# A change to a kernel

A Trainium2 kernel in raw Bass. Each change is traced through the code before it is run; then its result is given, and at the end why.

## The inputs

From the reference program:

~~~python
D_MODEL = 1024
BATCH = 1
SEQ = 512
DEPTH = 1
HEAD_DIM = 64
A_Q_HEADS = 8
A_KV_HEADS = 2
A_WINDOW = 128
B_GROUPS = ((128, 1), (512, 4), (2048, 16))
B_HEADS_PER_GROUP = 8
A_WIDTH = A_Q_HEADS * HEAD_DIM
B_WIDTH = B_HEADS_PER_GROUP * HEAD_DIM
N_BRANCHES = 2
N_BUCKETS = 32
MAX_DISTANCE = 1024
REL_HEADS = A_Q_HEADS + len(B_GROUPS) * B_HEADS_PER_GROUP
PROJ_SIZES = (A_WIDTH, A_KV_HEADS * HEAD_DIM, A_KV_HEADS * HEAD_DIM,
              len(B_GROUPS) * B_WIDTH, len(B_GROUPS) * B_WIDTH, len(B_GROUPS) * B_WIDTH,
              A_WIDTH, B_WIDTH, N_BRANCHES * D_MODEL)
IN_WIDTH = sum(PROJ_SIZES)
EPS = 1e-6
NEG_INF = -1e30
DEPTH_2 = 2
D_MIX = D_MODEL
A_HEADS = 4
A_WIDTH_2 = A_HEADS * HEAD_DIM
A_CHUNK = 128
B_HEADS = 8
B_DK = 64
B_DV = 64
B_WIDTH_2 = B_HEADS * B_DV
B_CONV = 4
B_CHUNK = 64
C_HEADS = 4
C_DK = 32
C_DV = 64
C_KEY = C_HEADS * C_DK
C_WIDTH = C_HEADS * C_DV
C_RANK = 16
C_TAU = 16.0
C_CHUNK = 64
D_FF = 2816
EPS_2 = 1e-5
def setup_inputs(seed=0):
    out = dict(first_inputs(seed))
    for name, value in second_inputs(seed + 1).items():
        if name != "x":
            out[name + "_2"] = value
    return out
def setup_inputs(seed=0):
    import zlib
    import numpy as np
    out = dict(_drawn_inputs(seed))
    spreads = {}
    factors = {'norm_gain': 8.0,
     'q_norm_a': 8.0,
     'k_norm_a': 8.0,
     'q_norm_b': 8.0,
     'k_norm_b': 8.0,
     'sink_a': 8.0,
     'b_merge': 8.0,
     'sgu_ln_g_2': 8.0,
     'sgu_ln_b_2': 58.326,
     'sgu_b_2': 3.52,
     'gdn_norm_g_2': 2.719,
     'gla_gate_up_2': 3.661,
     'gla_gate_b_2': 8.0,
     'gla_norm_g_2': 5.053}
    for name, (base, spread) in spreads.items():
        noise = np.random.default_rng([zlib.crc32(name.encode()), seed]).standard_normal(out[name].shape)
        drawn = base * np.exp(spread * noise) if base else spread * noise
        out[name] = jnp.asarray(drawn.astype(out[name].dtype))
    for name, factor in factors.items():
        out[name] = (out[name] * factor).astype(out[name].dtype)
    return out
~~~

## The kernel

This version passes the check below. Parts that the changes do not touch are left out, as marked.

~~~python
from contextlib import ExitStack
import numpy as np
import concourse.bass as bass
from concourse import mybir
F32 = mybir.dt.float32
F32R = mybir.dt.float32r
ALU = mybir.AluOpType
ACT = mybir.ActivationFunctionType
AXX = mybir.AxisListType.X
P = 128
TOK = 512
D = 1024
KT = D // P
# ... lines 14 to 21 left out
PAIRS = 4
# ... lines 23 to 35 left out
K1 = 1024
VIEW = (1, 1, 4, 4)
# ... lines 38 to 43 left out
MERGE0 = GATE0 + 4
BASE = MERGE0 + 12 + 4
TILES = 2 * MERGE0
UNITS = 128
# ... lines 48 to 55 left out
    return ("v" if r == 1 else "qk"[t], p)
def q_slot(n):
    return n % 4
def k_slot(n):
# ... lines 60 to 65 stand in the diff
def v_tile(n):
    return max(j for j in range(2 * PROJ) if tile_kind(j) == ("v", 0 if n < 4 else n - n % 2))
def slots():
    steps = [(6, 7), (8, 9), (10, 11)] + [(12 + 3 * i, 13 + 3 * i, 14 + 3 * i) for i in range(13)]
    share, last = {}, {0: -5, 1: -5, 2: -4, 3: -3, 4: -2, 5: -1}
    for n, tiles in enumerate(steps):
        size = [(j, 0.53 if tile_kind(j)[0] == "v" else 1.0) for j in tiles for _ in range(48 if tile_kind(j)[0] == "v" else 24)]
        total = sum(w for _, w in size)
# ... lines 74 to 84 left out
SLOTS = UNITS // 2
# ... lines 86 to 91 left out
P1_QN, P1_SINK, P1_BM = 8, 12, 16
# ... lines 93 to 103 left out
    for g, (mid, step) in enumerate(((255, 1), (255, 1), (127, 1), (127, 4))):
# ... lines 105 to 108 left out
def const_columns():
    at, parts = {}, []
    n = 0
    def put(name, a):
        nonlocal n
        a = np.asarray(a, np.float32).reshape(P, -1)
        at[name] = (n, a.shape[1])
        parts.append(a)
        n += a.shape[1]
    r = np.arange(P)
    put("ident", np.eye(P))
    put("head_mean", (r[:, None] // 64 == r[None, :] // 64) / 64.0)
    put("feat_mean", np.full((P, P), 1.0 / D))
    i, j = r[:, None] % CH, np.arange(CH)[None, :]
    put("eye64", i == j)
    put("upper64", i <= j)
    put("strict64", i < j)
    put("low1", (i == j + 1) & (j % 2 == 0))
    put("upT1", (j == i + 1) & (i % 2 == 0))
    for s in (2, 4, 8, 16, 32):
# ... lines 129 to 136 stand in the diff
    seln = np.zeros((P, 2, PAIRS))
    for base in (0, 32):
        for h in range(8):
            seln[base + h, h % 2, h // 2] = 1
    put("seln", seln)
    return at, np.concatenate(parts, 1)
CONST_AT, CONSTS = const_columns()
NC = CONSTS.shape[1]
# ... lines 145 to 150 left out
SIGNALS = {
    "mean_matrix_set": "1 / D is written",
    "apart_pe": "nobody waits for these three: such an increment stands between a wait and",
# ... lines 154 to 223 left out
    "h_tile": "a tile of h",
# ... lines 225 to 238 left out
    "tile_done": "the first tile of a chunk of the first block is in PSUM",
    "tile_copied": "a tile of q, k, v or a gate is in SBUF",
    "gate_silu": "silu of the gates",
    "att_scores": "scores",
    "att_logits": "with bias, and their minimum (they are negated)",
    "att_probs": "exp and its sum",
    "att_probs_t": "transposed in PSUM",
    "att_probs_sb": "and in SBUF",
# ... lines 247 to 256 stand in the diff
    "y_gated": "gated",
    "y_hi": "hi part",
    "y_lo": "lo part",
    "merge_gate": "sigmoid of a chunk's first tile",
    "merge_step": "gated branches, and their sum",
    "merge_hi": "hi part of the sum",
    "merge_lo": "lo part",
    "x1_hi": "hi part of the block's outcome",
# ... lines 265 to 288 left out
def program(nc, stream, pk, sg, consts, bias_consts, rel, p1, x_in, out):
    with ExitStack() as ctx:
        bias_dram_t = nc.dram_tensor("bias_rows", (4, 8, 512), F32)
# ... lines 292 to 294 left out
        def sb(name, kb, shape, dt=F32):
            return nc.alloc_sbuf_tensor_at(name, shape, dt, offset=OFS + int(kb * K1))
# ... lines 297 to 353 left out
        cols = sb("cols", 206.25, [P, 8])
        exp_root = cols[:, 7:8]
        ps = nc.alloc_psum_tensor("ps", [P, 8, TOK], F32)
# ... lines 357 to 363 left out
        kg = sb("kg", 104, [P, 4, TOK])
        vg = sb("vg", 112, [P, 4, TOK])
        bias_wide = sb("btw", 120, [P, 8, 384])
        group_out = sb("og", 132, [P, 4, 4, TOK])
        logits = sb("lg", 164, [P, 2, 384])
        probs = sb("pb", 167, [P, 3, 384])
        probs_t = sb("pt", 171.5, [P, 2, 384])
        neg_max = sb("nmc", 174.5, [P, 4, 32])
        prob_sum = sb("lc", 175, [P, 4, 32])
        bsq = sb("bsq", 175.5, [P, 6, TOK])
        bias_near = sb("bt1", 187.5, [P, 8, P])
        bias_far = sb("bt2", 191.5, [P, 8, P])
        params1 = sb("pk1", 206.5, [P, 32])
        mean_matrix = sb("fm", 128, [P, P])
        bias_cst = sb("c2", 132, [P, 2048])
# ... lines 379 to 391 stand in the diff
            a, w = CONST_AT[name]
            return const[:, a:a + w]
        sel = C("sel").rearrange("p (a b) -> p a b", a=PAIRS)
        seln = C("seln").rearrange("p (a b) -> p a b", a=2)
        head_mean2 = C("head_mean").rearrange("p (b i) -> p b i", b=2)[:, :, 0]
        def bc(v, n=NCH):
            return v.unsqueeze(1).to_broadcast([P, n, v.shape[1]])
# ... lines 399 to 403 left out
        evac = [sem("evac0"), sem("evac1")]
# ... lines 405 to 433 left out
                    mm = nc.tensor.matmul(ps[64 * b:64 * b + 64, bank, m * P:(m + 1) * P], ncol[:, 1, c:c + 1].to_broadcast([P, 64]), C("ident"), start=True, stop=True)
# ... lines 435 to 466 left out
                pe.sem_inc(s["apart_pe"], 1)
# ... lines 468 to 490 left out
                pe.sem_inc(s["apart_pe"], 1)
# ... lines 492 to 496 left out
                pe.sem_inc(s["apart_pe"], 1)
# ... lines 498 to 524 left out
                pe.sem_inc(s["apart_pe"], 1)
# ... lines 526 to 545 left out
        def in_products_act(l, act, round_chunk):
            ac = nc.scalar
            into = {IN_AU: (au, ACT.Gelu_apprx_tanh), IN_AV: (av, ACT.Gelu_apprx_tanh), IN_CR: (cr, ACT.Silu)}
            for j in range(IN_Z):
# ... lines 550 to 552 left out
                if j in into:
                    dst, fn = into[j]
                    if j == IN_AV:
                        src = ps[:, 2 * p:2 * p + 2, :].rearrange("p a (b c) -> p (a b) c", b=2)
                    else:
                        src = ps[:, 2 * p:2 * p + 2, :]
# ... lines 559 to 613 left out
        def in_products_dve(l, dve, rest_chunk):
            ve = nc.vector
            a0 = l * 16
            for j in range(IN_Z):
# ... lines 618 to 620 left out
                banks = ps[:, 2 * p:2 * p + 2, :]
# ... lines 622 to 705 left out
        def spatial_sums(l, dve):
            ve = nc.vector
            g0 = l * 16
# ... lines 709 to 715 left out
        def spatial_norm(l, dve):
            ve = nc.vector
            g0 = l * 16
# ... lines 719 to 756 left out
                    pe.sem_inc(s["apart_pe"], 1)
# ... lines 758 to 760 left out
                    pe.sem_inc(s["apart_pe"], 1)
# ... lines 762 to 777 left out
                pe.sem_inc(s["apart_pe"], 1)
# ... lines 779 to 806 left out
            pe.sem_inc(s["apart_pe"], 1)
# ... lines 808 to 814 left out
            pe.sem_inc(s["apart_pe"], 1)
            by_token(vT, 1, V_BANK[1])
            pe.wait_ge(evac[1], n_evac(l, 1, OFF_IN) + IN_Z // 2 + 1)
            pe.sem_inc(s["apart_pe"], 1)
# ... lines 819 to 822 left out
                pe.sem_inc(s["apart_pe"], 1)
# ... lines 824 to 828 left out
            pe.sem_inc(s["apart_pe"], 1)
# ... lines 830 to 833 left out
                    pe.sem_inc(s["apart_pe"], 1)
# ... lines 835 to 844 left out
                    pe.sem_inc(s["apart_pe"], 1)
# ... lines 846 to 857 left out
            pe.sem_inc(s["apart_pe"], 1)
# ... lines 859 to 873 left out
                pe.sem_inc(s["apart_pe"], 1)
# ... lines 875 to 879 left out
                    pe.sem_inc(s["apart_pe"], 1)
# ... lines 881 to 884 left out
                pe.sem_inc(s["apart_pe"], 1)
# ... lines 886 to 891 left out
        def mixer_act(l, act, round_chunk):
# ... lines 893 to 901 left out
            def gate(j):
# ... lines 903 to 953 left out
        def mixer_pool(l, pool):
            gp = nc.gpsimd
# ... lines 956 to 1074 left out
        def tiled(v, r):
            return view(v, r) if r == 4 else v.rearrange("p (a l) -> p a l", l=P)
        def back(v):
            return v.rearrange("p (a l) -> p a l", l=P)[:, :, ::-1]
# ... lines 1079 to 1098 left out
        def block1_pool(pool):
            gp = nc.gpsimd
# ... lines 1101 to 1109 left out
            def toeplitz(g, dst, m):
                src = bass.AP(bias_dram_t, g * 8 * 512, [[1, P], [512, 8], [1, m]])
# ... lines 1112 to 1115 left out
            for n in range(2, MERGE0 + 2):
                rest(pool, n, n % 2)
                if n == 8:
                    pool.wait_ge(s["att_logits"], 32)
                    toeplitz(1, bias_wide, 384).then_inc(s["bias_wide"], 16)
            for pr in range(PAIRS):
                pool.wait_ge(s["y_weighted"], 4 * pr + 4)
                gp.tensor_tensor(group_out[:, 1, pr, :], group_out[:, 1, pr, :], group_out[:, 2, pr, :], ALU.add).then_inc(s["y_sum"], 1)
                pool.wait_ge(s["y_sum"], 2 * pr + 1)
                gp.tensor_tensor(group_out[:, 1, pr, :], group_out[:, 1, pr, :], group_out[:, 3, pr, :], ALU.add).then_inc(s["y_sum"], 1)
                for b in range(2):
                    k = 2 * pr + b
                    pool.wait_ge(s["y_hi"], k + 1)
# ... lines 1129 to 1135 stand in the diff
        X_SLOT = (0, 1, 3, 5)
        def block1_act(act, round_chunk):
            ac = nc.scalar
            def first_chunk(p):
                act.wait_ge(landed[p], 16)
                ac.activation(wh[:, p, :], raw[:, p, :], ACT.Copy).then_inc(s["chunk_hi"], 1)
# ... lines 1142 to 1149 left out
            ac.activation(bsq[:, 2, :], ps[:, 5, :], ACT.Sqrt, bias=eps_col("eps_l2")).then_inc(s["rms_x"], 1)
            first_chunk(1)
            for k in range(KT):
                act.wait_ge(s["h_tile"], k + 1)
                ac.activation(xh[:, k, :], h_new[:, k % 4, :], ACT.Copy).then_inc(s["h_tile_hi"], 1)
            def copy_out(j):
                c, t = divmod(j, 2)
                kind, a = tile_kind(j)
                act.wait_ge(s["chunk_used"] if t else s["tile_done"], c + 1)
                src = ps[:, j % 2, :]
# ... lines 1160 to 1166 left out
                else:
# ... lines 1168 to 1170 left out
                    if kind == "q":
                        ac.activation(back(bsq[:, m % 2, :]), tiled(src, r), ACT.Square).then_inc(s["qk_square"], 1)
                        ac.activation(back(qg[:, q_slot(a), :]), tiled(src, r), ACT.Copy).then_inc(s["tile_copied"], 1)
                    else:
                        ac.activation(own(bsq[:, m % 2, :], r), view(src, r), ACT.Square).then_inc(s["qk_square"], 1)
                        ac.activation(own(kg[:, k_slot(a), :], r), view(src, r), ACT.Copy).then_inc(s["tile_copied"], 1)
            def root(m):
# ... lines 1178 to 1180 left out
                ac.activation(bsq[:, 2 + m % 2, :], ps[:, norm_bank(m), :], ACT.Sqrt, bias=eps_col("eps_l2")).then_inc(s["qk_std"], 1)
            for q in range(-2, SLOTS + 3):
# ... lines 1183 to 1185 left out
                if q == -1:
                    root(0)
                    root(1)
                if q >= 5 and q % 4 == 1:
# ... lines 1190 to 1195 stand in the diff
                        w = P * len(key_tiles(g, i))
                        c = i * 8 + h
                        act.wait_ge(s["att_logits"], u + 1)
                        if u >= 3:
                            act.wait_ge(s["att_probs_t"], u - 2)
                        ac.activation(probs[:, u % 3, 0:w], logits[:, u % 2, 0:w], ACT.Exp, scale=-1.0, bias=neg_max[:, g, c:c + 1],
                                      accum_out=prob_sum[:, g, c:c + 1]).then_inc(s["att_probs"], 1)
                if q >= 0 and q in NORM_AT:
                    root(NORM_AT.index(q))
# ... lines 1205 to 1244 stand in the diff
                for t in range(2):
                    k = 2 * j + t
                    ac.activation(xh[:, k, :], x[:, k, :], ACT.Copy).then_inc(s["x1_hi"], 1)
                round_chunk(n + 2, p)
                n += 1
        def out_pair(act, n):
            g = ORDER[n // 4]
            act.wait_ge(s["att_values"], 8 * n + 8)
            nc.scalar.activation(tiled(group_out[:, g, n % 4, :], VIEW[g]), back(ps[:, 7, :]), ACT.Copy).then_inc(s["att_out"], 1)
        def block1_dve(dve, rest_chunk):
# ... lines 1255 to 1257 left out
            ve.tensor_scalar(cols[:, 3:4], params1[:, P1_QN:P1_QN + 1], -0.125, None, ALU.mult).then_inc(s["columns_negated"], 1)
            ve.tensor_scalar(cols[:, 4:5], params1[:, P1_QN + 2:P1_QN + 3], -0.125, None, ALU.mult).then_inc(s["columns_negated"], 1)
            ve.tensor_scalar(cols[:, 5:6], params1[:, P1_SINK:P1_SINK + 1], -1.0, None, ALU.mult).then_inc(s["columns_negated"], 1)
            dve.wait_ge(s["rms_x"], 1)
            ve.reciprocal(bsq[:, 4, :], bsq[:, 2, :]).then_inc(s["rrms_x"], 1)
            dve.wait_ge(s["rrms_x"], 1)
            for k in range(KT):
                if k >= 4:
                    dve.wait_ge(s["h_tile_lo"], k - 3)
                ve.scalar_tensor_tensor(out=h_new[:, k % 4, :], in0=x[:, k, :], scalar=params1[:, k:k + 1], in1=bsq[:, 4, :], op0=ALU.mult, op1=ALU.mult).then_inc(s["h_tile"], 1)
# ... lines 1268 to 1275 left out
            def normed(m):
                kind, a = tile_kind(QK[m])
# ... lines 1278 to 1280 left out
                dst = qg[:, q_slot(a), :] if kind == "q" else kg[:, k_slot(a), :]
# ... lines 1282 to 1290 left out
            for q in range(SLOTS + 1):
                if q >= 1:
                    for v in (2 * q - 2, 2 * q - 1):
# ... lines 1294 to 1298 left out
                        ve.tensor_copy(probs_t[:, v % 2, 0:w], ps[:, probs_bank(v), 0:w]).then_inc(s["att_probs_sb"], 1)
                if q < SLOTS:
# ... lines 1301 to 1308 left out
                    for u in (2 * q, 2 * q + 1):
# ... lines 1310 to 1313 left out
                        if u >= 2:
                            dve.wait_ge(s["att_probs"], u - 1)
                        ve.tensor_tensor_reduce(out=logits[:, u % 2, 0:w], in0=ps[:, 4 + u % 2, 0:w], in1=bias_of(g, h, i), scale=1.0, scalar=3e38,
                                                op0=ALU.add, op1=ALU.min, accum_out=neg_max[:, g, c:c + 1]).then_inc(s["att_logits"], 1)
                if q - 1 >= 0 and q - 1 in NORM_AT:
                    m = NORM_AT.index(q - 1)
# ... lines 1320 to 1380 stand in the diff
                ve.tensor_tensor(x[:, 2 * j:2 * j + 2, :], x[:, 2 * j:2 * j + 2, :], ps[:, 2 * p:2 * p + 2, :], ALU.add).then_inc(evac[p], 1)
                rest_chunk(n + 2, p)
                n += 1
        def block1_pe(pe):
# ... lines 1385 to 1395 left out
            def begin(n):
                pe.wait_ge(s["chunk_lo"], n + 1)
                if n >= MERGE0 + 2:
                    pe.wait_ge(evac[n % 2], (n - MERGE0) // 2)
            def features(n, kk, rh, rl, dst, w0, width, block):
                p = n % 2
                steps = [(w, r, k) for k in range(kk) for w, r in ((wh, rh), (wh, rl), (wl, rh))]
                for m, (w, r, k) in enumerate(steps):
                    mm = te.matmul(dst, w[:, p, w0 + k * block:w0 + k * block + P], r(k), start=(m == 0), stop=(m == len(steps) - 1))
                return mm
# ... lines 1406 to 1413 left out
                            mm.then_inc(s["chunk_used"] if t else s["tile_done"], 1)
# ... lines 1415 to 1418 left out
            def h_tiles():
                for j in range(2, TILES):
                    c, t = divmod(j, 2)
                    p = c % 2
                    kind, a = tile_kind(j)
# ... lines 1424 to 1426 left out
                    if j - 2 in QK:
                        pe.wait_ge(s["qk_square"], QK.index(j - 2) + 1)
                    if kind == "v":
                        w, r = VW[ORDER[a // 4]], VIEW[ORDER[a // 4]]
                        for tt in (2 * t, 2 * t + 1):
                            dst = ps[:, j % 2, w * (tt % 2):w * (tt % 2) + w]
                            for k in range(KT):
                                for m, (x_, w_) in enumerate(((xh, wh), (xl, wh), (xh, wl))):
                                    mm = te.matmul(dst, tokens(x_[:, k, :], r, tt), w_[:, p, k * w:(k + 1) * w], start=(k == 0 and m == 0), stop=(k == KT - 1 and m == 2))
                                    end = tt % 2 == 1 and k == KT - 1 and m == 2
                                    if end:
                                        mm.then_inc(s["chunk_used"] if t else s["tile_done"], 1)
                                    yield end
                    else:
                        for k in range(KT):
                            for m, (w_, x_) in enumerate(((wh, xh), (wh, xl), (wl, xh))):
                                mm = te.matmul(ps[:, j % 2, :], w_[:, p, 256 * k + P * t:256 * k + P * t + P], x_[:, k, :], start=(k == 0 and m == 0), stop=(k == KT - 1 and m == 2))
                                end = k == KT - 1 and m == 2
                                if end:
                                    mm.then_inc(s["chunk_used"] if t else s["tile_done"], 1)
                                yield end
            def head_mean(m):
                pe.wait_ge(s["qk_square"], m + 1)
# ... lines 1450 to 1455 stand in the diff
                while not next(stream_of):
                    pass
                if j == 2:
                    head_mean(0)
                    head_mean(1)
            pe.wait_ge(s["bias_row"], 2)
            for q in range(SLOTS + 2):
                if q >= 2:
                    two = (2 * q - 4, 2 * q - 3)
                    n, g, _, i = unit(two[0])
                    pe.wait_ge(s["att_probs_sb"], two[1] + 1)
                    if two[0] % 8 == 0:
                        pe.wait_ge(s["tile_copied"], v_tile(n) + 1)
                        if n:
                            pe.wait_ge(s["att_out"], n)
# ... lines 1471 to 1480 left out
                if 1 <= q < SLOTS + 1:
                    two = (2 * q - 2, 2 * q - 1)
                    if q == 1:
                        pe.wait_ge(s["qk_std"], 2)
                    for v in two:
                        _, g, _, i = unit(v)
                        pe.wait_ge(s["att_probs"], v + 1)
                        if v >= 2:
                            pe.wait_ge(s["att_probs_sb"], v - 1)
# ... lines 1490 to 1495 stand in the diff
                    js = key_tiles(g, i)
                    if two[0] % 8 == 0:
                        pe.wait_ge(s["qk_normed"], normed_by(n))
                    if q:
                        pe.wait_ge(s["att_logits"], 2 * q)
                    for a, j in enumerate(js):
# ... lines 1502 to 1506 left out
                                mm.then_inc(s["att_scores"], 1)
                if q in NORM_AT:
                    head_mean(NORM_AT.index(q))
# ... lines 1510 to 1528 stand in the diff
                    mm.then_inc(s["chunk_used"], 1)
# ... lines 1530 to 1570 stand in the diff
                    for k in range(KT):
                        if k % 2 == 0:
                            pe.wait_ge(s["merge_lo"], k // 2 + 1)
                        for t in range(2):
                            c = 256 * k + P * t
                            for a, (w, r) in enumerate(((wh, merge_h), (wh, merge_l), (wl, merge_h))):
# ... lines 1577 to 1580 left out
                mm.then_inc(s["chunk_used"], 1)
# ... lines 1582 to 1599 left out
        def _(pool):
            gp = nc.gpsimd
# ... lines 1602 to 1626 left out
        def _(act):
            ac = nc.scalar
            def round_chunk(n, p):
                act.wait_ge(landed[p], (n - p) * 8 + 16)
                act.wait_ge(s["chunk_used"], n - 1)
                ac.activation(wh[:, p, :], raw[:, p, :], ACT.Copy).then_inc(s["chunk_hi"], 1)
# ... lines 1633 to 1722 left out
        def _(dve):
            ve = nc.vector
            def rest_chunk(n, p):
                dve.wait_ge(s["chunk_hi"], n + 1)
                ve.tensor_tensor(wl[:, p, :], raw[:, p, :], wh[:, p, :].bitcast(F32), ALU.subtract).then_inc(s["chunk_lo"], 1)
# ... lines 1728 to 1777 left out
            def norm(l, w, last):
# ... lines 1779 to 1798 left out
                ve.tensor_tensor(lncol[:, 1, :], col_ps[:, 4:8], lncol[:, 1, :], ALU.subtract).then_inc(s["ln_column"], 1)
                dve.wait_ge(s["ln_std"], n + 1)
                ve.reciprocal(lncol[:, 3, :], lncol[:, 2, :]).then_inc(s["ln_column"], 1)
                dve.wait_ge(s["chunk_lo"], last)
# ... lines 1803 to 1811 left out
                low(KT - 1)
            dve.memset(mean_matrix[:, :], 1.0 / D).then_inc(s["mean_matrix_set"], 1)
            dve.memset(cols[:, 0:1], EPS2 / ALPHA ** 2).then_inc(s["columns_set"], 1)
            dve.memset(cols[:, 1:2], EPS2).then_inc(s["columns_set"], 1)
            dve.memset(cols[:, 2:3], EPS_L2).then_inc(s["columns_set"], 1)
            dve.memset(exp_a[:, :], 0.0).then_inc(s["columns_set"], 1)
            dve.wait_ge(s["columns_set"], 4)
            dve.sem_inc(s["level_t"], 8)
            block1_dve(dve, rest_chunk)
            with dve.Fori(0, LAYERS) as l:
                dve.wait_ge(s["chunk_lo"], c_no(l, OFF_UP1) + 2)
                dve.sem_inc(s["apart_dve"], 1)
# ... lines 1824 to 1834 left out
                def add_tiles(ready, k, tiles, done):
# ... lines 1836 to 1839 left out
                    ve.scalar_tensor_tensor(out=x[:, k:k + tiles, :], in0=ps[:, b:b + tiles, :], scalar=1.0 / ALPHA, in1=x[:, k:k + tiles, :], op0=ALU.mult, op1=ALU.add).then_inc(done, 1)
# ... lines 1841 to 1862 left out
                add_tiles((s["chunk_used"], n_out + OUTP), 7, 1, evac[1])
# ... lines 1864 to 1874 left out
        def _(pe):
            te = nc.tensor
            def accumulate(dst, ks, wslice, rh, rl, start, stop):
                steps = []
# ... lines 1879 to 1912 left out
            def chunk_n(l, off, i, p):
                n = c_no(l, off) + i
                pe.wait_ge(s["chunk_lo"], n + 1)
                for t in range(4):
                    steps = [(xx, w, k) for k in range(KT) for xx, w in ((xh, wh), (xl, wh), (xh, wl))]
                    dst = ps[:, 2 * p + t // 2, 256 * (t % 2):256 * (t % 2) + 256]
# ... lines 1919 to 1959 left out
            def sums(l, w):
# ... lines 1961 to 2008 left out
                pe.sem_inc(s["apart_pe"], 1)
# ... lines 2010 to 2022 left out
                        pe.sem_inc(s["apart_pe"], 1)
# ... lines 2024 to 2067 left out
                pe.sem_inc(s["apart_pe"], 1)
                down(l, 2, OFF_DN2)
                norm(l, 2)
def blocks(w, cols):
    k, n = w.shape
    return w.reshape(k // P, P, n // cols, cols).transpose(2, 1, 0, 3).reshape(n // cols, P, k // P * cols)
# ... lines 2074 to 2113 left out
def first_chunks(a):
    w = a["w_in"][0]
    qa, ka, va, qb, kb, vb, ga, gb, mg = (w[:, c:c + n] for c, n in (
        (0, 512), (512, 128), (640, 128), (768, 1536), (2304, 1536), (3840, 1536), (5376, 512), (5888, 512), (6400, 2048)))
    k2 = np.concatenate([ka[:, 64 * h:64 * h + 64] for h in (0, 0, 1, 1)], 1)
    def two(a, i, b, j):
        return blocks(np.concatenate([a[:, P * i:P * i + P], b[:, P * j:P * j + P]], 1), 256)
    out = [two(qa, 0, k2, 0), pad(blocks(va, 128)), two(qa, 1, qa, 2), two(k2, 1, qa, 3)]
    for g in ORDER[1:]:
        q, k, v = (m[:, 512 * (g - 1):512 * g] for m in (qb, kb, vb))
        for d in range(2):
            out += [two(q, 2 * d, k, 2 * d), blocks(v[:, 256 * d:256 * d + 256], 256), two(q, 2 * d + 1, k, 2 * d + 1)]
    for h in range(2):
# ... lines 2127 to 2142 stand in the diff
    parts = first_chunks(a)
    for l in range(LAYERS):
        parts += layer_chunks(a, l)
    parts.append(np.zeros((2, P, 2048), np.float32))
    small = [layer_params(a, l) for l in range(LAYERS)]
    return {
        "stream": np.concatenate(parts, 0),
        "pk": np.stack([p for p, _ in small]),
# ... lines 2151 to 2168 left out
~~~

## The check

Each version is built for the chip and then run in the instruction-level simulator with its race detector on. The run must end, and the outputs must be finite and agree with the reference within bounds. A version can fail by a data race, a semaphore race, a deadlock, NaN or inf, wrong values, a read of memory that it has not written, or a refusal by the build. The simulator fills memory that was never written with NaN and refuses most reads of bytes that still belong to an earlier tile.

## Change 1, to the kernel above

~~~diff
--- before.py
+++ after.py
@@ -60,6 +60,8 @@
     return n // 2 if n < 4 else (n + 2) % 4
 def v_col(n):
     return 0 if n < 4 else 256 * ((n // 2 + 1) % 2)
+MERGE = [("gate", 0, 0), ("gate", 0, 1), ("gate", 1, 0), ("gate", 1, 1), ("w", 0, 0), ("gate", 2, 0), ("gate", 2, 1), ("w", 1, 0),
+         ("gate", 3, 0), ("gate", 3, 1), ("w", 2, 0), ("w", 3, 0)]
 QK = [j for j in range(2 * PROJ) if tile_kind(j)[0] in "qk"]
 def normed_by(n):
     return 1 + max(m for m, j in enumerate(QK) if tile_kind(j) in (("q", n), ("k", n - n % 2 if n < 4 else n)))
@@ -129,8 +131,9 @@
         put(f"upT{s}", ((i // s) % 2 == 0) & (j // s == i // s + 1))
     put("upper128", r[:, None] <= r[None, :])
     put("keep", np.tile((np.arange(TOK) % CH != 0)[None, :], (P, 1)))
+    put("flip", np.eye(P)[::-1])
     sel = np.zeros((P, PAIRS, P))
-    for base in (0, 32):
+    for base in (0, 32, 64, 96):
         for h in range(8):
             sel[base + h, h // 2, 64 * (h % 2):64 * (h % 2) + 64] = 1
     put("sel", sel)
@@ -247,10 +250,8 @@
     "att_values": "times the values",
     "att_out": "a pair of heads' outputs in SBUF",
     "stat_ps": "maxima, then sums as rows in PSUM",
-    "stat_max": "maxima in SBUF (ScalarE)",
-    "stat_sum": "sums in SBUF, then steps of the shared maxima",
-    "stat_exp": "factors' exponentials",
-    "stat_factor": "steps of the factors",
+    "stat_step": "VectorE's steps of the shared maxima, the denominators and the factors",
+    "stat_exp": "exponentials of the factors, then of the sink",
     "y_factor": "a pair's factors over its features",
     "y_weighted": "outputs times factors",
     "y_sum": "sums of the dilated groups",
@@ -379,13 +380,17 @@
         bias_rows = sb("brow", 146, [P, 2, TOK])
         rel_table = sb("relb", 154, [P, 32])
         h_new = sb("hb", 155, [P, 4, TOK])
-        stat_rows = sb("rw", 96, [P, 12, TOK])
-        shared = sb("sgl", 191.5, [P, 2, TOK])
+        stats = sb("stt", 174.5, [P, 280])
+        stat_exps = sb("ste", 104, [P, 4, P])
+        stat_factors = sb("stf", 106, [P, 4, P])
+        shared = sb("sgl", 108, [P, 2, P])
+        denominators = sb("std", 109, [P, 2, P])
+        stat_terms = sb("stm", 110, [P, 4, P])
         zg = sb("zg", 120, [P, 6, TOK])
         zg_far = sb("zgf", 176, [P, 2, TOK])
         yh = sb("yh", 164, [P, 8, TOK], F32R)
         yl = sb("yl", 180, [P, 8, TOK], F32R)
-        merge = sb("mt", 96, [P, 3, 2, TOK])
+        merge = sb("mt", 96, [P, 5, 2, TOK])
         merge_h = sb("mh", 132, [P, 8, TOK], F32R)
         merge_l = sb("ml", 148, [P, 8, TOK], F32R)
         def C(name):
@@ -1129,7 +1134,7 @@
                     gp.tensor_tensor(yl[:, 4 * b + pr, :], group_out[:, b, pr, :], yh[:, 4 * b + pr, :].bitcast(F32), ALU.subtract).then_inc(s["y_lo"], 1)
             for f in range(4):
                 pool.wait_ge(s["merge_hi"], f + 1)
-                gp.tensor_tensor(merge_l[:, 2 * f:2 * f + 2, :], merge[:, 2, :, :], merge_h[:, 2 * f:2 * f + 2, :].bitcast(F32), ALU.subtract).then_inc(s["merge_lo"], 1)
+                gp.tensor_tensor(merge_l[:, 2 * f:2 * f + 2, :], merge[:, 4, :, :], merge_h[:, 2 * f:2 * f + 2, :].bitcast(F32), ALU.subtract).then_inc(s["merge_lo"], 1)
             for k in range(KT):
                 pool.wait_ge(s["x1_hi"], k + 1)
                 gp.tensor_tensor(xl[:, k, :], x[:, k, :], xh[:, k, :].bitcast(F32), ALU.subtract).then_inc(s["x_parts"], 1)
@@ -1190,6 +1195,10 @@
                     if q == 5:
                         act.wait_ge(s["bias_dram"], 32)
                     out_pair(act, q // 4 - 1)
+                if q == SLOTS + 1:
+                    act.wait_ge(s["stat_step"], 5)
+                    ac.activation(stat_exps[:, :, :], stat_exps[:, :, :], ACT.Exp).then_inc(s["stat_exp"], 1)
+                    ac.activation(denominators[:, 0, :], shared[:, 0, :], ACT.Exp, bias=params1[:, P1_SINK:P1_SINK + 1]).then_inc(s["stat_exp"], 1)
                 if 0 <= q < SLOTS:
                     for u in (2 * q, 2 * q + 1):
                         _, g, h, i = unit(u)
@@ -1205,40 +1214,32 @@
                 for j in done:
                     if j % 2:
                         round_chunk(j // 2 + 2, j // 2 % 2)
-            for g in range(4):
-                act.wait_ge(s["stat_ps"], g + 1)
-                ac.activation(tiled(stat_rows[0:8, g, :], VIEW[g]), back(ps[0:8, 2 + g, :]), ACT.Copy).then_inc(s["stat_max"], 1)
             act.wait_ge(s["tile_copied"], TILES)
             for i in range(3):
                 ac.activation(zg[:, 2 * i:2 * i + 2, :], zg[:, 2 * i:2 * i + 2, :], ACT.Silu).then_inc(s["gate_silu"], 1)
             ac.activation(zg_far[:, :, :], zg_far[:, :, :], ACT.Silu).then_inc(s["gate_silu"], 1)
-            act.wait_ge(s["stat_sum"], 4 + 5)
-            ac.activation(stat_rows[0:8, 9:12, :], stat_rows[0:8, 9:12, :], ACT.Exp).then_inc(s["stat_exp"], 1)
-            ac.activation(stat_rows[0:8, 8, :], stat_rows[0:8, 8, :], ACT.Exp).then_inc(s["stat_exp"], 1)
-            ac.activation(shared[0:8, 0, :], shared[0:8, 0, :], ACT.Exp, bias=params1[0:8, P1_SINK:P1_SINK + 1]).then_inc(s["stat_exp"], 1)
             def y_parts(pr):
                 for b in range(2):
                     act.wait_ge(s["y_gated"], 2 * pr + b + 1)
                     ac.activation(yh[:, 4 * b + pr, :], group_out[:, b, pr, :], ACT.Copy).then_inc(s["y_hi"], 1)
             n = MERGE0
-            for f in range(4):
-                for b in range(3):
-                    p = n % 2
-                    act.wait_ge(s["chunk_used"], n + 1)
-                    if b < 2:
-                        if f and b == 0:
-                            act.wait_ge(s["merge_step"], 2 * f)
-                        for t in range(2):
-                            c = P1_BM + 8 * b + 2 * f + t
-                            ac.activation(merge[:, b, t, :], ps[:, 2 * p + t, :], ACT.Sigmoid, bias=params1[:, c:c + 1]).then_inc(
-                                *((s["merge_gate"], 1) if t == 0 else (evac[p], 1)))
-                    round_chunk(n + 2, p)
-                    if f == 0 and b < 2:
-                        for pr in ((0,), (1, 2, 3))[b]:
-                            y_parts(pr)
-                    n += 1
-                act.wait_ge(s["merge_step"], 2 * f + 2)
-                ac.activation(merge_h[:, 2 * f:2 * f + 2, :], merge[:, 2, :, :], ACT.Copy).then_inc(s["merge_hi"], 1)
+            for m, (kind, f, b) in enumerate(MERGE):
+                p = n % 2
+                for pr in {0: (0,), 1: (1,), 2: (2, 3)}.get(m, ()):
+                    y_parts(pr)
+                act.wait_ge(s["chunk_used"], n + 1)
+                if kind == "gate":
+                    if f >= 2 and b == 0:
+                        act.wait_ge(s["merge_step"], 2 * f - 2)
+                    for t in range(2):
+                        c = P1_BM + 8 * b + 2 * f + t
+                        ac.activation(merge[:, 2 * (f % 2) + b, t, :], ps[:, 2 * p + t, :], ACT.Sigmoid, bias=params1[:, c:c + 1]).then_inc(
+                            *((s["merge_gate"], 1) if t == 0 else (evac[p], 1)))
+                round_chunk(n + 2, p)
+                if kind == "w":
+                    act.wait_ge(s["merge_step"], 2 * f + 2)
+                    ac.activation(merge_h[:, 2 * f:2 * f + 2, :], merge[:, 4, :, :], ACT.Copy).then_inc(s["merge_hi"], 1)
+                n += 1
             for j in range(4):
                 p = n % 2
                 act.wait_ge(evac[p], (n - MERGE0) // 2 + 1)
@@ -1320,61 +1321,68 @@
                     rstd_of(m, 0, 256)
                     rstd_of(m, 256, 512)
                     normed(m)
-            for g in range(4):
-                dve.wait_ge(s["stat_ps"], 5 + g)
-                ve.tensor_copy(tiled(stat_rows[0:8, 4 + g, :], VIEW[g]), back(ps[0:8, (6, 7, 2, 3)[g], :])).then_inc(s["stat_sum"], 1)
-            dve.wait_ge(s["stat_max"], 4)
-            ve.tensor_scalar(shared[0:8, 0, :], stat_rows[0:8, 0, :], cols[0:8, 5:6], None, ALU.min).then_inc(s["stat_sum"], 1)
-            ve.tensor_tensor(shared[0:8, 1, :], stat_rows[0:8, 1, :], stat_rows[0:8, 2, :], ALU.min).then_inc(s["stat_sum"], 1)
-            dve.wait_ge(s["stat_sum"], 6)
-            ve.tensor_tensor(shared[0:8, 1, :], shared[0:8, 1, :], stat_rows[0:8, 3, :], ALU.min).then_inc(s["stat_sum"], 1)
-            ve.tensor_tensor(stat_rows[0:8, 8, :], shared[0:8, 0, :], stat_rows[0:8, 0, :], ALU.subtract).then_inc(s["stat_sum"], 1)
-            dve.wait_ge(s["stat_sum"], 7)
-            ve.tensor_tensor(stat_rows[0:8, 9:12, :], shared[0:8, 1, :].unsqueeze(1).to_broadcast([8, 3, TOK]), stat_rows[0:8, 1:4, :], ALU.subtract).then_inc(s["stat_sum"], 1)
-            dve.wait_ge(s["stat_exp"], 3)
-            ve.tensor_tensor(stat_rows[0:8, 4:8, :], stat_rows[0:8, 4:8, :], stat_rows[0:8, 8:12, :], ALU.mult).then_inc(s["stat_factor"], 1)
-            dve.wait_ge(s["stat_factor"], 1)
-            ve.tensor_tensor(shared[0:8, 0, :], shared[0:8, 0, :], stat_rows[0:8, 4, :], ALU.add).then_inc(s["stat_factor"], 1)
-            ve.tensor_tensor(shared[0:8, 1, :], stat_rows[0:8, 5, :], stat_rows[0:8, 6, :], ALU.add).then_inc(s["stat_factor"], 1)
-            dve.wait_ge(s["stat_factor"], 3)
-            ve.tensor_tensor(shared[0:8, 1, :], shared[0:8, 1, :], stat_rows[0:8, 7, :], ALU.add).then_inc(s["stat_factor"], 1)
-            dve.wait_ge(s["stat_factor"], 4)
-            ve.reciprocal(shared[0:8, :, :], shared[0:8, :, :]).then_inc(s["stat_factor"], 1)
-            dve.wait_ge(s["stat_factor"], 5)
-            ve.tensor_tensor(stat_rows[0:8, 8, :], stat_rows[0:8, 8, :], shared[0:8, 0, :], ALU.mult).then_inc(s["stat_factor"], 1)
-            ve.tensor_tensor(stat_rows[0:8, 9:12, :], stat_rows[0:8, 9:12, :], shared[0:8, 1, :].unsqueeze(1).to_broadcast([8, 3, TOK]), ALU.mult).then_inc(s["stat_factor"], 1)
+            top, total = (ps[:, b, :].rearrange("p (g t) -> p g t", g=4) for b in (4, 5))
+            def step(n):
+                dve.wait_ge(s["stat_step"], n)
+            def shared_of(v):
+                return v.unsqueeze(1).to_broadcast([P, 3, P])
+            dve.wait_ge(s["stat_ps"], 1)
+            ve.tensor_scalar(shared[:, 0, :], top[:, 0, :], cols[:, 5:6], None, ALU.min).then_inc(s["stat_step"], 1)
+            ve.tensor_copy(shared[:, 1, :], top[:, 1, :]).then_inc(s["stat_step"], 1)
+            for g in (2, 3):
+                step(g)
+                ve.tensor_tensor(shared[:, 1, :], shared[:, 1, :], top[:, g, :], ALU.min).then_inc(s["stat_step"], 1)
+            ve.tensor_tensor(stat_exps[:, 0, :], shared[:, 0, :], top[:, 0, :], ALU.subtract).then_inc(s["stat_step"], 1)
+            step(4)
+            ve.tensor_tensor(stat_exps[:, 1:4, :], shared_of(shared[:, 1, :]), top[:, 1:4, :], ALU.subtract).then_inc(s["stat_step"], 1)
+            dve.wait_ge(s["stat_exp"], 1)
+            dve.wait_ge(s["stat_ps"], 2)
+            ve.tensor_tensor(stat_terms[:, :, :], stat_exps[:, :, :], total, ALU.mult).then_inc(s["stat_step"], 1)
+            step(7)
+            dve.wait_ge(s["stat_exp"], 2)
+            ve.tensor_tensor(denominators[:, 0, :], denominators[:, 0, :], stat_terms[:, 0, :], ALU.add).then_inc(s["stat_step"], 1)
+            ve.tensor_tensor(denominators[:, 1, :], stat_terms[:, 1, :], stat_terms[:, 2, :], ALU.add).then_inc(s["stat_step"], 1)
+            step(9)
+            ve.tensor_tensor(denominators[:, 1, :], denominators[:, 1, :], stat_terms[:, 3, :], ALU.add).then_inc(s["stat_step"], 1)
+            step(10)
+            ve.reciprocal(denominators[:, :, :], denominators[:, :, :]).then_inc(s["stat_step"], 1)
+            step(11)
+            ve.tensor_tensor(stat_factors[:, 0, :], stat_exps[:, 0, :], denominators[:, 0, :], ALU.mult).then_inc(s["stat_step"], 1)
+            ve.tensor_tensor(stat_factors[:, 1:4, :], stat_exps[:, 1:4, :], shared_of(denominators[:, 1, :]), ALU.mult).then_inc(s["stat_step"], 1)
             n = MERGE0
             dve.wait_ge(s["chunk_lo"], n + 2)
             for pr in range(PAIRS):
                 dve.wait_ge(s["y_factor"], pr + 1)
                 for g in range(4):
-                    ve.tensor_tensor(group_out[:, g, pr, :], group_out[:, g, pr, :], ps[:, 4 + g, :], ALU.mult).then_inc(s["y_weighted"], 1)
-                if pr < 2:
-                    rest_chunk(n + 2 + pr, pr)
+                    og = group_out[:, g, pr, :].rearrange("p (i t) -> p i t", t=P)
+                    ve.tensor_tensor(og, og, ps[:, 4:8, g * P:(g + 1) * P], ALU.mult).then_inc(s["y_weighted"], 1)
+                if pr in (1, 2):
+                    rest_chunk(n + 1 + pr, pr - 1)
                 dve.wait_ge(s["gate_silu"], 4)
                 for b in range(2):
                     dve.wait_ge(s["y_weighted"], 4 * pr + 4)
                     if b:
                         dve.wait_ge(s["y_sum"], 2 * pr + 2)
                     ve.tensor_tensor(group_out[:, b, pr, :], group_out[:, b, pr, :], gate_tile(4 * (pr // 2) + 2 * b + pr % 2), ALU.mult).then_inc(s["y_gated"], 1)
-            for f in range(4):
-                for b in range(3):
-                    p = n % 2
-                    if b == 2:
-                        dve.wait_ge(s["chunk_used"], n + 1)
-                        dve.wait_ge(evac[1 - p], (n - 1 - MERGE0) // 2 + 1)
-                        dve.wait_ge(evac[p], (n - MERGE0) // 2)
-                        if f:
-                            dve.wait_ge(s["merge_lo"], f)
-                        ve.tensor_tensor(merge[:, 2, :, :], merge[:, 0, :, :], ps[:, 2 * p:2 * p + 2, :], ALU.mult).then_inc(evac[p], 1)
-                        ve.tensor_tensor(merge[:, 1, :, :], merge[:, 1, :, :], ps[:, 4 + 2 * (f % 2):6 + 2 * (f % 2), :], ALU.mult).then_inc(s["merge_step"], 1)
-                        dve.wait_ge(s["merge_step"], 2 * f + 1)
-                        dve.wait_ge(evac[p], (n - MERGE0) // 2 + 1)
-                        ve.tensor_tensor(merge[:, 2, :, :], merge[:, 2, :, :], merge[:, 1, :, :], ALU.add).then_inc(s["merge_step"], 1)
-                        dve.wait_ge(s["merge_step"], 2 * f + 2)
-                    if f or b == 2:
-                        rest_chunk(n + 2, p)
-                    n += 1
+            for m, (kind, f, b) in enumerate(MERGE):
+                p = n % 2
+                if kind == "w":
+                    dve.wait_ge(s["chunk_used"], n + 1)
+                    dve.wait_ge(evac[0], MERGE.index(("gate", f, 0)) // 2 + 1)
+                    dve.wait_ge(evac[1], MERGE.index(("gate", f, 0)) // 2 + 1)
+                    dve.wait_ge(evac[p], m // 2)
+                    if f:
+                        dve.wait_ge(s["merge_lo"], f)
+                    g0 = 2 * (f % 2)
+                    ve.tensor_tensor(merge[:, 4, :, :], merge[:, g0, :, :], ps[:, 2 * p:2 * p + 2, :], ALU.mult).then_inc(evac[p], 1)
+                    ve.tensor_tensor(merge[:, g0 + 1, :, :], merge[:, g0 + 1, :, :], ps[:, 4 + g0:6 + g0, :], ALU.mult).then_inc(s["merge_step"], 1)
+                    dve.wait_ge(s["merge_step"], 2 * f + 1)
+                    dve.wait_ge(evac[p], m // 2 + 1)
+                    ve.tensor_tensor(merge[:, 4, :, :], merge[:, 4, :, :], merge[:, g0 + 1, :, :], ALU.add).then_inc(s["merge_step"], 1)
+                    dve.wait_ge(s["merge_step"], 2 * f + 2)
+                if m >= 2:
+                    rest_chunk(n + 2, p)
+                n += 1
             for j in range(4):
                 p = n % 2
                 dve.wait_ge(s["chunk_used"], n + 1)
@@ -1450,6 +1458,23 @@
                 if m >= 2:
                     pe.wait_ge(s["qk_std"], m)
                 te.matmul(ps[:, norm_bank(m), :], C("head_mean"), bsq[:, m % 2, :], start=True, stop=True).then_inc(s["qk_ms"], 1)
+            def statistics():
+                pe.wait_ge(s["qk_std"], len(QK))
+                pe.wait_ge(s["att_logits"], UNITS)
+                pe.wait_ge(s["att_probs"], UNITS)
+                pe.sem_inc(s["apart_pe"], 1)
+                for kind in range(2):
+                    for g in range(4):
+                        for i in range(4):
+                            dst = ps[32 * i:32 * i + 32, 4 + kind, g * P:(g + 1) * P]
+                            if VIEW[g] == 1:
+                                c = 128 * kind + 32 * g + 8 * i
+                                mm = te.matmul(dst, stats[:, c:c + 32], C("flip"), start=True, stop=True)
+                            else:
+                                for r in range(4):
+                                    c = 128 * kind + 32 * g + 8 * r
+                                    mm = te.matmul(dst.rearrange("p (l r) -> p r l", r=4)[:, r], stats[:, c:c + 32], C("flip")[:, 32 * i:32 * i + 32], start=True, stop=True)
+                    mm.then_inc(s["stat_ps"], 1)
             h_first()
             stream_of = h_tiles()
             for j in range(2, 6):
@@ -1490,6 +1515,8 @@
                         for a in range(len(key_tiles(g, i))):
                             mm = te.transpose(ps[:, probs_bank(v), a * P:(a + 1) * P], probs[:, v % 3, a * P:(a + 1) * P], C("ident"))
                         mm.then_inc(s["att_probs_t"], 1)
+                if q == SLOTS:
+                    statistics()
                 if q < SLOTS:
                     two = (2 * q, 2 * q + 1)
                     n, g, _, i = unit(two[0])
@@ -1510,19 +1537,6 @@
                 for u in (2 * q, 2 * q + 1):
                     for _ in range(SHARE.get(u, 0)):
                         next(stream_of)
-            pe.wait_ge(s["qk_std"], len(QK))
-            pe.wait_ge(s["att_logits"], UNITS)
-            pe.wait_ge(s["att_probs"], UNITS)
-            for kind, src, banks in ((0, neg_max, (2, 3, 4, 5)), (1, prob_sum, (6, 7, 2, 3))):
-                for g in range(4):
-                    if kind and g == 0:
-                        pe.wait_ge(s["att_probs_sb"], UNITS)
-                        pe.wait_ge(s["att_out"], 16)
-                    if kind and g == 2:
-                        pe.wait_ge(s["stat_max"], 2)
-                    for i in range(4):
-                        mm = te.transpose(ps[0:8, banks[g], i * P:(i + 1) * P], src[:, g, 8 * i:8 * i + 8], C("ident"))
-                    mm.then_inc(s["stat_ps"], 1)
             def h_tile(n, t):
                 mm = features(n, KT, lambda k: xh[:, k, :], lambda k: xl[:, k, :], ps[:, 2 * (n % 2) + t, :], t * P, P, 256)
                 if t:
@@ -1530,41 +1544,33 @@
             def factors(pr):
                 if pr:
                     pe.wait_ge(s["y_weighted"], 4 * pr)
-                for g in range(4):
-                    mm = te.matmul(ps[:, 4 + g, :], sel[0:8, pr, :], stat_rows[0:8, 8 + g, :], start=True, stop=True)
+                else:
+                    pe.wait_ge(s["att_out"], 16)
+                    pe.wait_ge(s["stat_step"], 13)
+                for i in range(4):
+                    mm = te.matmul(ps[:, 4 + i, :], sel[32 * i:32 * i + 8, pr, :], stat_factors[32 * i:32 * i + 8, :, :].rearrange("p g t -> p (g t)"), start=True, stop=True)
                 mm.then_inc(s["y_factor"], 1)
             n = MERGE0
-            begin(n)
             pe.wait_ge(s["tile_copied"], TILES)
-            h_tile(n, 0)
-            h_tile(n, 1)
-            pe.wait_ge(s["stat_max"], 4)
-            pe.wait_ge(s["stat_sum"], 4)
-            begin(n + 1)
-            h_tile(n + 1, 0)
-            pe.wait_ge(s["stat_factor"], 7)
-            factors(0)
-            h_tile(n + 1, 1)
-            for pr in range(1, PAIRS):
-                factors(pr)
-            for f in range(4):
-                if f:
-                    for c in (n, n + 1):
-                        begin(c)
-                        h_tile(c, 0)
-                        h_tile(c, 1)
-                begin(n + 2)
+            for m, (kind, f, b) in enumerate(MERGE):
+                begin(n)
                 p = n % 2
-                if f == 0:
-                    pe.wait_ge(s["y_lo"], 8)
-                if f >= 2:
-                    pe.wait_ge(s["merge_step"], 2 * f - 2)
-                for b in range(2):
+                if kind == "gate":
                     for t in range(2):
-                        dst = ps[:, (2 * p if b == 0 else 4 + 2 * (f % 2)) + t, :]
-                        mm = features(n + 2, 4, lambda k: yh[:, 4 * b + k, :], lambda k: yl[:, 4 * b + k, :], dst, 1024 * b + t * P, P, 256)
-                mm.then_inc(s["chunk_used"], 1)
-                n += 3
+                        h_tile(n, t)
+                        if 2 * m + t in (0, 1, 3, 4):
+                            factors((0, 1, 3, 4).index(2 * m + t))
+                else:
+                    if f == 0:
+                        pe.wait_ge(s["y_lo"], 8)
+                    if f >= 2:
+                        pe.wait_ge(s["merge_step"], 2 * f - 2)
+                    for b in range(2):
+                        for t in range(2):
+                            dst = ps[:, (2 * p if b == 0 else 4 + 2 * (f % 2)) + t, :]
+                            mm = features(n, 4, lambda k: yh[:, 4 * b + k, :], lambda k: yl[:, 4 * b + k, :], dst, 1024 * b + t * P, P, 256)
+                    mm.then_inc(s["chunk_used"], 1)
+                n += 1
             for j in range(4):
                 begin(n)
                 if j == 0:
@@ -2127,16 +2133,17 @@
         c = slice(256 * h, 256 * h + 256)
         out += [blocks(ga[:, c], 256), blocks(gb[:, c], 256)]
     wa, wb = blocks(a["w_branch_a"][0], 256), blocks(a["w_branch_b"][0], 256)
-    for f in range(4):
-        c = 256 * f
-        out += [blocks(mg[:, c:c + 256], 256), blocks(mg[:, D + c:D + c + 256], 256), np.concatenate([wa[f:f + 1], wb[f:f + 1]], 2)]
+    for kind, f, b in MERGE:
+        c = D * b + 256 * f
+        out.append(blocks(mg[:, c:c + 256], 256) if kind == "gate" else np.concatenate([wa[f:f + 1], wb[f:f + 1]], 2))
     return out + [blocks(a["w_out"][0], 256)]
 def first_params(a):
     p = np.zeros((P, 32), np.float32)
     p[:, 0:8] = a["norm_gain"][0].reshape(KT, P).T
     for m, name in enumerate(("q_norm_a", "k_norm_a", "q_norm_b", "k_norm_b")):
         p[:, P1_QN + m] = np.concatenate([a[name][0]] * 2)
-    p[0:8, P1_SINK] = a["sink_a"][0]
+    for base in (0, 32, 64, 96):
+        p[base:base + 8, P1_SINK] = a["sink_a"][0]
     p[:, P1_BM:P1_BM + 16] = a["b_merge"][0].reshape(16, P).T
     return p
 def lay_out(a):
~~~

### Trace

1. Hunks in order.
 - `MERGE`: 12 entries giving the new chunk order.
 - Constants gain `flip` (128 columns), and `sel` now has bases 0/32/64/96.
 - Semaphores `stat_max`, `stat_sum` and `stat_factor` go, and `stat_step` comes.
 - SBUF: `stats` [P,280] at 174.5, `stat_exps` 104, `stat_factors` 106, `shared` 108, `denominators` 109, `stat_terms` 110; `merge` has 5 slots at 96.
 - Pool reads `merge[:, 4]`.
 - ACT takes two exponentials at `q == SLOTS + 1`, and its merge loop follows `MERGE`.
 - DVE has a new statistics chain, a weighting over `ps[:, 4:8, ...]`, and a merge loop over `MERGE`.
 - PE has `statistics()` into banks 4 and 5, `factors` over four row groups, and a new merge loop.
 - The host emits chunks in `MERGE` order and replicates the sink.

2. `stats` spans 1120 bytes from 174.5 KiB. `neg_max` (174.5) and `prob_sum` (175) fill columns 0..255, and columns 256..279 lie on `bsq[:, 0, 0:24]`. The highest slice starts at c = 128+96+24 = 248 and ends at 279. Are the alias bytes written and quiet? ACT's squares wrote them, and `pe.wait_ge(s["qk_std"], len(QK))` follows the last `head_mean`. `zg_far` starts at 176, past byte 175.594. `yh[:, 5]` (174..176) is written only after `y_gated`, which depends on `stat_ps`. This is ordered.

3. Does `flip` reproduce the old layout? out[h,t] = stats[127-t, h], which is the old `back`. For VIEW 4, token 4l+r with l = 32i+l' reads `flip[:, 32i+l']`, so stats[127-l, 8r+h]. That matches interleaved tokens. Column 32g+8i+h is `neg_max[:, g, i*8+h]`. Values agree.

4. Are the banks free? At q = 64 PE has waited `att_logits` 128, so DVE has finished reading scores in banks 4 and 5. Every matmul is start and stop, so clearing bits loses no partial sum. Output starts 0/32/64/96 are column tiles the Trainium skill's TensorE page allows. `factors` uses row starts 0/32/64/96 with each row group in its own bank 4+i, so different row tiles never share a bank. `att_out` 16 and `stat_step` 13 guard the first overwrite of banks 4..7.

5. Could the junk rows (8..31 of each quadrant) overflow? `stat_exps` is a minimum minus one of its own members, so it is at most 0 and its exp at most 1. The sink exponent has `shared[:, 0]` at most -sink, with 0 in rows outside the eight heads. Denominators sum positive sums or squares, so a zero needs an exact zero square together with underflow elsewhere. No overflow is visible.

6. DVE `stat_step` is now counted from zero. `shared[:, 0]` makes 1. The copy into `shared[:, 1]` makes 2. g=2 does `step(2)` and makes 3. g=3 does `step(3)` and makes 4. `stat_exps[:, 0, :]` makes 5. Then `step(4)`, and `stat_exps[:, 1:4, :]` makes 6. `stat_terms` makes 7, the two denominators 8 and 9, the third addition 10, the reciprocal 11, and the factors 12 and 13. The waits `step(7)`, `step(9)`, `step(10)`, `step(11)` and PE's 13 all match.

7. What does ACT wait for? It runs `act.wait_ge(s["stat_step"], 5)` and then `ac.activation(stat_exps[:, :, :], stat_exps[:, :, :], ACT.Exp)`. The operand covers all four groups. Value 5 means only group 0's exponent has landed. Groups 1..3 are written by the instruction that brings the count to 6. Is another order present? ACT's earlier instruction at q = 65 is `out_pair(act, 15)`, which waits on `att_values`, a PE count. PE does not wait on `stat_step` before `factors`. `dve.wait_ge(s["stat_exp"], 1)` comes after DVE's write and orders only later work. So ACT's read and in-place write of `stat_exps[:, 1:4]` and DVE's write of the same bytes have no edge either way. The engines run separate streams, and the overview page of the Trainium skill calls such access a hazard. This is a data race on 104.5..106 KiB.

8. Does the second activation have its input? `shared[:, 0]` was complete at count 1, and `denominators[:, 0]` is read after `stat_exp` 2. That part is ordered.

9. Deadlock check. PE posts `stat_ps` at q = 64 with needs already met by DVE's logits and ACT's exponentials and roots. DVE leaves its loop at q = 64, ACT gets 5 and posts `stat_exp`, and DVE proceeds. Nothing circular.

10. Merge loop. m indices: w0=4, w1=7, w2=10, w3=11.
 - For w2 the gates are m=5 and m=6. The stated wait gives `evac[0]` ≥ 3, while m=6 is its fourth increment. Is that short? `dve.wait_ge(evac[p], m // 2)` with p=0, m=10 asks for 5, which covers it.
 - w3: gates 8 and 9, waits of 5 each, enough. w0 and w1 ask for 1 and 2, enough.
 - Slot reuse: gate f=2 waits `merge_step` 2, f=3 waits 4, which are the ends of w0 and w1.
 - `merge[:, 2]` (104..108) overwrites `stat_factors` after m=2's `chunk_used`, and `factors(3)` was issued at 2m+t = 4, before that increment.
 - `merge[:, 4]` is guarded by `merge_lo`.

11. Early handshakes: DVE's `rest_chunk` at pr=1 and 2 gives chunks n+2 and n+3, whose ACT roundings come at m=0 and 1. ACT's `y_parts(1)` needs factors issued after `h_tile(n, 1)` of m=0. No cycle. The offset of `const`, which grows 512 bytes, is in omitted lines.

12. Weighing: the layout, banks, merge counts and handshakes close on printed lines. The wait for 5 where the operand needs 6 does not, and the missing edge exists on every schedule. A race-detector report on `stat_exps[:, 1:4]` is the forecast; wrong values could only follow it.

Verdict before the run: it fails with a data race (chance of passing: 3 in 100).

### Result

The version read memory that it had not written, or went out of bounds.

~~~text
RuntimeError: Attempt to read data for sbuf tensor stt_124 (id: 81) accessed memory that's potentially conflicting with
  - nmc_113 (line 297, 
~~~

## Trying a fix

The message refuses a read through `stt`, the tensor `stats`, because its bytes may belong to `nmc`, the tensor `neg_max`. It is cut after that name. Both start at 174.5 KiB. VectorE writes minima through `neg_max` and ScalarE writes sums through `prob_sum` at 175 KiB, but the change's `statistics()` reads them through a third tensor that nothing writes. The byte ownership, which step 2 passed over, has to be mended: one 256-column tensor must own both, with `neg_max` and `prob_sum` as views of it. The same slip sits in columns 256 to 279, which are bytes of `bsq`: for sums of group 3, r = 1, 2, 3 start at 232, 240, 248 and end at 264, 272, 280. Those slices must be clipped, with the lower rows filled first. Step 7's fault is mended too: the exponential needs `stat_step` 6.

~~~diff
--- before.py
+++ after.py
@@ -370,6 +370,7 @@
         probs = sb("pb", 167, [P, 3, 384])
         probs_t = sb("pt", 171.5, [P, 2, 384])
-        neg_max = sb("nmc", 174.5, [P, 4, 32])
-        prob_sum = sb("lc", 175, [P, 4, 32])
+        stats = sb("stt", 174.5, [P, 256])
+        neg_max = stats[:, 0:128].rearrange("p (g c) -> p g c", g=4)
+        prob_sum = stats[:, 128:256].rearrange("p (g c) -> p g c", g=4)
         bsq = sb("bsq", 175.5, [P, 6, TOK])
         bias_near = sb("bt1", 187.5, [P, 8, P])
@@ -381,5 +382,4 @@
         rel_table = sb("relb", 154, [P, 32])
         h_new = sb("hb", 155, [P, 4, TOK])
-        stats = sb("stt", 174.5, [P, 280])
         stat_exps = sb("ste", 104, [P, 4, P])
         stat_factors = sb("stf", 106, [P, 4, P])
@@ -1197,5 +1197,5 @@
                     out_pair(act, q // 4 - 1)
                 if q == SLOTS + 1:
-                    act.wait_ge(s["stat_step"], 5)
+                    act.wait_ge(s["stat_step"], 6)
                     ac.activation(stat_exps[:, :, :], stat_exps[:, :, :], ACT.Exp).then_inc(s["stat_exp"], 1)
                     ac.activation(denominators[:, 0, :], shared[:, 0, :], ACT.Exp, bias=params1[:, P1_SINK:P1_SINK + 1]).then_inc(s["stat_exp"], 1)
@@ -1472,7 +1472,10 @@
                                 mm = te.matmul(dst, stats[:, c:c + 32], C("flip"), start=True, stop=True)
                             else:
+                                c = 128 * kind + 32 * g
+                                te.matmul(dst, stats[:, c:c + 32], C("flip"), start=True, stop=True)
                                 for r in range(4):
                                     c = 128 * kind + 32 * g + 8 * r
-                                    mm = te.matmul(dst.rearrange("p (l r) -> p r l", r=4)[:, r], stats[:, c:c + 32], C("flip")[:, 32 * i:32 * i + 32], start=True, stop=True)
+                                    w = min(32, 256 - c)
+                                    mm = te.matmul(dst.rearrange("p (l r) -> p r l", r=4)[0:w, r], stats[:, c:c + w], C("flip")[:, 32 * i:32 * i + 32], start=True, stop=True)
                     mm.then_inc(s["stat_ps"], 1)
             h_first()
~~~

All statistics are now written and read through `stt`, and no slice passes column 255. The clipped matmuls still write the eight heads' rows, and the filling matmul leaves finite sums below them; both are TensorE writes in queue order. Waiting for 6 covers all of `stat_exps` and closes no cycle. What remains is a left-out line that may use the two replaced tensors as tensors, and faults in the merge that the first stop hid. Chance of passing: 68 in 100.

The patched version passed the check.

The run confirms the patched version as a whole on the simulator; it was not run on a chip. The wait for 6 cures the race that step 7 found. For the heads' rows the shared tensor changes no address or value, so there it only satisfies byte ownership, while clipping removes real reads of `bsq`. No overlap of the change's layout is lost; 16 filling matmuls are added. No hunk was tested alone.

## Why change 1 failed

The rule comes from the check, which refuses most reads of bytes that still belong to an earlier tile: bytes belong to the tensor that wrote them, even when the address is right. Before the change, the transposes read `neg_max` and `prob_sum` under the names through which they were written, eight columns at a time, so no slice left its tensor.

The second rule is that an instruction must be ordered, by its own wait or by another edge, after the last write of all that its operand covers. The exponentials formerly waited for `stat_sum` 9, which included the step over `stat_rows[0:8, 9:12, :]`. No run reported the short wait.

The aliased read looks harmless on a chip (not run). The code puts the right bytes at those addresses, and the foreign columns reach only rows 8 to 31 of a quadrant, which `factors` never reads. The short wait is different: engines run separate streams, so nothing there holds ScalarE back from groups 1 to 3.

The trace in hindsight. Step 2 stood at the fault and passed it. It recorded that `neg_max` and `prob_sum` "fill columns 0..255" of `stats`, asked only whether the alias bytes were "written and quiet", and ended "This is ordered". It assumed that order and address suffice, without asking which tensor had written the bytes. The check's own sentence and the absence of any write to `stats` would have shown the refusal.

Step 7 holds as a reading of the code, and the patched version waits for 6, so it lacks that second fault.

Step 12 ranked wrongly. ACT's exponentials need `stat_step`, whose first increment follows `dve.wait_ge(s["stat_ps"], 1)`, and PE raises `stat_ps` only after the refused matmuls. The recounts of steps 6 and 10 hold.

To carry over. When a change adds a second tensor over the addresses of existing ones in order to read them together, look for a write under the new name before its first read. Correct bytes and complete semaphores do not satisfy this simulator.
